# A change to a kernel

A Trainium2 kernel in raw Bass. Each change is traced through the code before it is run; then its result is given, and at the end why.

## The inputs

From the reference program:

~~~python
D_MODEL = 1024
BATCH = 1
SEQ = 1024
DEPTH = 2
DEC_BATCH = 8
DEC_SEQ = 8
PAST_LEN = 4096
PAGE_SIZE = 128
N_META = 16
W_A = D_MODEL // 4
W_B = D_MODEL // 4
W_C = D_MODEL // 2
D_MIX = W_A + W_B + W_C
H_A = 4
BW_A = W_A // H_A
CONV_W = 4
LRU_C = 8.0
HD_B = 64
H_B = W_B // HD_B
LORA_W = 32
LORA_A = 32
GN_EPS = 64e-5
H_C = 8
V_DIM = W_C // H_C
NOPE_DIM = 64
ROPE_DIM = 32
Q_RANK = D_MODEL // 4
KV_RANK = D_MODEL // 4
ROPE_THETA = 10000.0
Q_BLOCK = 128
ATTN_SCALE = (NOPE_DIM + ROPE_DIM) ** -0.5
DN_ALPHA = (2 * DEPTH) ** 0.25
DN_BETA = (8 * DEPTH) ** -0.25
_SEG = (W_A, W_A, W_B, W_B, Q_RANK, KV_RANK, ROPE_DIM, W_C)
D_IN = sum(_SEG)
SPLIT_IDX = tuple(int(i) for i in np.cumsum(_SEG)[:-1])
F32 = jnp.float32
NEG_INF = -1e30
kernel_name = 'hymba_rglru_rwkv7_mla_step'
~~~

The reference program's inputs, by name, type and shape:

~~~text
x_prompt: float32 [1, 1024, 1024]
x_sample: float32 [8, 8, 1024]
cache_ckv: float32 [2, 320, 128, 256]
cache_krope: float32 [2, 320, 128, 32]
state_conv: float32 [2, 8, 3, 256]
state_lru: float32 [2, 8, 256]
state_shift: float32 [2, 8, 256]
state_wkv: float32 [2, 8, 4, 64, 64]
page_table: int32 [8, 32]
meta_tokens: float32 [16, 1024]
w_in: float32 [2, 1024, 2080]
conv_w: float32 [2, 4, 256]
conv_b: float32 [2, 256]
lru_wr: float32 [2, 4, 64, 64]
lru_br: float32 [2, 256]
lru_wi: float32 [2, 4, 64, 64]
lru_bi: float32 [2, 256]
lru_lambda: float32 [2, 256]
rk_mix: float32 [2, 5, 256]
rk_wr: float32 [2, 256, 256]
rk_wk: float32 [2, 256, 256]
rk_wv: float32 [2, 256, 256]
rk_w0: float32 [2, 256]
rk_w1: float32 [2, 256, 32]
rk_w2: float32 [2, 32, 256]
rk_a0: float32 [2, 256]
rk_a1: float32 [2, 256, 32]
rk_a2: float32 [2, 32, 256]
rk_kk: float32 [2, 256]
rk_ka: float32 [2, 256]
rk_rk: float32 [2, 4, 64]
rk_gn_g: float32 [2, 256]
rk_gn_b: float32 [2, 256]
q_norm: float32 [2, 256]
kv_norm: float32 [2, 256]
w_uq: float32 [2, 256, 768]
w_uk: float32 [2, 256, 8, 64]
w_uv: float32 [2, 256, 8, 64]
w_out: float32 [2, 1024, 1024]
ln_g: float32 [2, 1024]
ln_b: float32 [2, 1024]
~~~

## The kernel

This version passes the check below. Parts that the changes do not touch are left out, as marked.

~~~python
from contextlib import ExitStack
import numpy as np
import concourse.bass as bass
from concourse import mybir
F32 = mybir.dt.float32
I32 = mybir.dt.int32
U32 = mybir.dt.uint32
ALU = mybir.AluOpType
ACT = mybir.ActivationFunctionType
AX = mybir.AxisListType.X
P = 128
DEPTH = 2
D = 1024
DK = D // P
N_META, SEQ = 16, 1024
TP = N_META + SEQ
NB, TS = 8, 8
NS = NB * TS
T = TP + NS
NG = 3
G = T // NG
GP = TP - 2 * G
# ... lines 23 to 28 left out
H_C, NOPE, ROPE, VD = 8, 64, 32, 64
R = 256
PAGE, N_PAGES, N_POOL = 128, 32, 320
PAST = PAGE * N_PAGES
SCALE = (NOPE + ROPE) ** -0.5
ALPHA = (2 * DEPTH) ** 0.25
NEG = -1e30
Z_TILES = ["ua0", "ua1", "kr", "ckv0", "ckv1", "cq0", "cq1", "ub0", "ub1",
           "g0", "g1", "g2", "g3", "g4", "g5", "g6", "g7"]
Z_W = [64 if z == "kr" else P for z in Z_TILES]
Z_AT = [sum(Z_W[:i]) for i in range(len(Z_W))]
Z_COLS = sum(Z_W)
Z_LOADS = [0, 5, 10, 15, 17]
N_ZL = len(Z_LOADS) - 1
CH = 32
RT_P = -(-TP // P)
RT = RT_P + NB * CH // P
RROWS = RT * P
RS0 = RT_P * P
PF = {}
for _n, _w in (("conv_w", 2 * CW), ("conv_b", 2), ("br", 2), ("bi", 2), ("lam", 2), ("mix", 10),
# ... lines 50 to 57 left out
C_NEW = C_ROW + RT
# ... lines 59 to 62 left out
def constants():
# ... lines 64 to 75 left out
    for n, m in enumerate(sq):
# ... lines 77 to 87 left out
    c[:, C_ROW:C_ROW + RT] = held.reshape(RT, P).T
# ... lines 89 to 97 left out
def carve(work, *shapes):
    at, out = 0, []
    for shape in shapes:
        n = int(np.prod(shape))
# ... lines 102 to 112 left out
def par(m, name, n):
    a = PF[name][0] + n
    return m.pfs[:, a:a + 1]
def at(work, start, *shape):
    return carve(work[:, start:start + int(np.prod(shape))], shape)[0]
X_AT = 9216
W_AT = (26678, 21558)
# ... lines 120 to 128 left out
def decoder(nc, consts, xT, x_tok, w_z, lru_w, pf, prow, lnrow, sconv, slru, sshift,
            swkv, rk_w, rk_w1, rk_w2, wuq, wuk, wukT, wuv, w_out, cache_ckv,
            cache_kr, pages_at, xres, o_ckv, o_kr, o_conv, o_lru, o_shift, o_wkv):
    ctx = ExitStack()
    with ctx:
        m = Memory()
        m.consts, m.xT, m.x_tok, m.w_z, m.lru_w, m.pf, m.prow, m.lnrow = \
            consts, xT, x_tok, w_z, lru_w, pf, prow, lnrow
        m.sconv, m.slru, m.sshift, m.swkv, m.rk_w, m.rk_w1, m.rk_w2, m.wuq = \
            sconv, slru, sshift, swkv, rk_w, rk_w1, rk_w2, wuq
        m.wuk, m.wukT, m.wuv, m.w_out, m.cache_ckv, m.cache_kr, m.pages_at = \
            wuk, wukT, wuv, w_out, cache_ckv, cache_kr, pages_at
# ... lines 141 to 153 left out
        m.psum = ctx.enter_context(nc.psum_tensor("psum", [P, 8, 512], F32))
        m.bank = [m.psum[:, i, :] for i in range(8)]
# ... lines 156 to 159 left out
        m.ckv = sb("ckv", [P, 2, T])
# ... lines 161 to 164 left out
        m.work = sb("work", [P, WORK])
        m.qrr = m.work[:, WORK - H_C * NS:WORK]
        m.qrep = [m.ub[:, :, 1:1 + 2 * H_C * NS],
                  m.work[:, WORK - 5 * H_C * NS:WORK - H_C * NS].rearrange("p (c n) -> p c n", c=2)]
        m.pages = sb("pages", [P, NB * N_PAGES // KEYS], U32)
        pages_in = sb("pages_in", [P, NB * N_PAGES // KEYS], I32)
        m.s_const = sem("s_const", False)
        m.s_x0 = [sem(f"s_x0_{c}", False) for c in range(4)]
        m.pages_in = pages_in
        m.s_ub = sem("s_ub", False)
        for layer in range(DEPTH):
            m.layer = layer
            for build in BLOCKS:
                build(nc, m)
            lo, hi = min(m.layer_sems), max(m.layer_sems)
# ... lines 180 to 189 stand in the diff
    m.s_ld = sem("s_ld2")
    s_par = sem("s_par")
    s_z = sem("s_z")
    s_ze = sem("s_ze")
    s_aux = sem("s_aux")
    s_auxe = sem("s_auxe")
    s_xc = sem("s_xc")
    s_lam = sem("s_lam")
    s_c8 = sem("s_c8")
    s_tanh = sem("s_tanh")
    s_sq = sem("s_sq")
    s_exp = sem("s_exp")
    s_m2 = sem("s_m2")
    s_mult = sem("s_mult")
    s_dve = sem("s_dve1")
# ... lines 205 to 210 left out
    UA = CX + TP + NB * (CX + TS)
    xT = at(m.work, X_AT, DK, T)
    xc, r_sb, i_sb, th, slru, lam, c8, hend, shift, shend = carve(
        m.work[:, 0:X_AT], (2, T), (2, T), (2, T), (2, T), (2, NB), (8, 2), (2, 2), (2, 1 + NB), (2, NB), (2, 1 + NB))
    ua, lru_w, root = carve(m.work[:, X_AT + DK * T:W_AT[1]], (2, UA), (2, 2, P), (2, G))
    mixed, ub, ckv, cq, kr = m.mixed, m.ub, m.ckv, m.cq, m.kr
# ... lines 217 to 220 left out
    aux = m.bank[6:8]
    sq = {"ckv": mixed[:, 4:6, :], "cq": mixed[:, 2:4, :]}
    one = const[:, C_ONE * P:(C_ONE + 1) * P]
    N_PAR = 16 * 6
    def span(g):
        return slice(g * G, (g + 1) * G)
    def smp(x):
        return x[:, TP:T].rearrange("p (s t) -> p s t", s=NB)
    with nc.Block() as block:
        @block.sync
        def _(sp):
# ... lines 232 to 245 left out
            sp.dma_start(lru_w, m.lru_w[layer]).then_inc(s_par, 16)
# ... lines 247 to 255 left out
            sp.wait_ge(s_ze, Z_TILES.index("ub1") + 1)
# ... lines 257 to 267 left out
            sp.wait_ge(s_xc, 2)
# ... lines 269 to 275 left out
            sp.dma_start(m.o_ckv[layer], ckv[:, :, :]).then_inc(s_out, 16)
# ... lines 277 to 282 left out
        def _(pool):
# ... lines 284 to 289 left out
            pool.wait_ge(s_ze, Z_TILES.index("ub1") + 1)
# ... lines 291 to 296 left out
        def _(pe):
            def product(i, n, k):
                g = max(j for j in range(N_ZL) if Z_LOADS[j] <= i)
                lo = Z_AT[i] - Z_AT[Z_LOADS[g]]
                rows = slice(64, P) if Z_TILES[i] == "kr" else slice(0, P)
                return nc.tensor.matmul(zb[i % 2][n][rows, 0:G], z_weights(m, g)[:, k, lo:lo + Z_W[i]],
                                        xT[:, k, span(n)], start=k == 0, stop=k == DK - 1)
            for job, i in Z_JOBS:
                if job == "z" and layer == 0 and i < 2:
                    for k in range(DK if i == 0 else 0):
                        if k % 2 == 0:
                            pe.wait_ge(m.s_x0[k // 2], 32)
                        for j in range(2):
                            for n in range(NG):
                                last = product(j, n, k)
                            if k == DK - 1:
                                last.then_inc(s_z, 1)
                elif job == "z":
                    if layer == 0 and i == 2:
                        pe.wait_ge(m.s_const, 48)
                    if i in Z_LOADS[1:]:
                        pe.wait_ge(s_w[Z_LOADS.index(i)], 16)
                    if i >= 2:
                        pe.wait_ge(s_ze, i - 1)
                    for n in range(NG):
                        for k in range(DK):
                            last = product(i, n, k)
# ... lines 324 to 334 stand in the diff
                        pe.wait_ge(s_auxe, AUX_AT[job, i] + n - 1)
                        pe.wait_ge(s_sq, i + 1)
                        nc.tensor.matmul(aux[(AUX_AT[job, i] + n) % 2][:, 0:G], one,
                                         sq[("ckv", "cq")[i]][:, 0, span(n)], start=True, stop=True).then_inc(s_aux, 1)
        @block.scalar
        def _(act):
            act.wait_ge(s_par, N_PAR)
            nc.scalar.activation(lam[:, 0, :], m.pfs[:, PF["lam"][0]:PF["lam"][0] + 2], ACT.Abs).then_inc(s_lam, 1)
            act.wait_ge(s_lam, 1)
            nc.scalar.activation(lam[:, 1, :], lam[:, 0, :], ACT.Exp, scale=-1.0).then_inc(s_lam, 1)
            act.wait_ge(s_c8, 1)
            nc.scalar.activation(lam[:, 3, :], lam[:, 2, :], ACT.Ln).then_inc(s_lam, 1)
            for job, i in Z_JOBS:
                name = Z_TILES[i]
                if job == "z":
                    act.wait_ge(s_z, i + 1)
                    bank = zb[i % 2]
                    b = int(name[-1]) if name != "kr" else 0
                    for n in range(NG):
                        src = bank[n][:, 0:G]
                        w = G if n < 2 else GP
                        if name[0] == "g":
                            if (n, i) == (0, Z_TILES.index("g6")):
                                act.wait_ge(s_m2, 2)
                            last = nc.scalar.activation(mixed[:, b, span(n)], src, ACT.Silu)
                        elif name == "kr":
                            last = nc.scalar.copy(kr[64:P, span(n)], bank[n][64:P, 0:G])
                        elif name[:-1] in sq:
                            if (name, n) == ("ckv1", 0):
                                act.wait_ge(s_kr, 1)
                            nc.scalar.copy({"cq": cq, "ckv": ckv}[name[:-1]][:, b, span(n)], src)
                            last = nc.scalar.activation(sq[name[:-1]][:, b, span(n)], src, ACT.Square)
                        else:
                            if (layer, name, n) == (0, "ub0", 0):
                                act.wait_ge(m.s_ub, 1)
                            to, off, smpl = (ua, CX, ua_s[b][:, :, CX:CX + TS]) if name[:2] == "ua" else \
                                            (ub, 1, ub_s[b][:, :, 0:TS])
                            last = nc.scalar.copy(to[:, b, off + n * G:off + n * G + w], src[:, 0:w])
                            if n == 2:
# ... lines 374 to 383 stand in the diff
                    for b in range(2):
                        nc.scalar.activation(th[:, b, :], r_sb[:, b, :], ACT.Tanh,
                                             scale=c8[:, 1, b:b + 1]).then_inc(s_tanh, 1)
                if job == "exp":
                    act.wait_ge(s_tanh, 2)
                    for b in range(2):
                        nc.scalar.activation(r_sb[:, b, :], r_sb[:, b, :], ACT.Exp,
                                             scale=c8[:, 0, b:b + 1]).then_inc(s_exp, 1)
                if job == "root":
                    for b in range(2):
                        act.wait_ge(s_m2, b + 1)
                        nc.scalar.activation(th[:, b, :], th[:, b, :], ACT.Sqrt).then_inc(s_mult, 1)
                if job == "norm":
                    for n in range(NG):
                        k = NG * i + n
                        act.wait_ge(s_aux, AUX_AT[job, i] + n + 1)
                        if k >= 2:
                            act.wait_ge(s_root, k - 1)
                        nc.scalar.activation(root[:, k % 2, :], aux[(AUX_AT[job, i] + n) % 2][:, 0:G], ACT.Sqrt,
                                             scale=1.0 / R, bias=const[:, C_EPS:C_EPS + 1]).then_inc(s_auxe, 1)
        @block.vector
        def _(dve):
# ... lines 406 to 426 left out
            for b in range(2):
                dve.wait_ge(s_ze, b + 1)
                for tap in range(CW):
                    w = par(m, "conv_w", 2 * tap + b)
                    for out, src in ((xc[:, b, 0:TP], ua[:, b, tap:tap + TP]),
                                     (smp(xc[:, b, :]), ua_s[b][:, :, tap:tap + TS])):
                        if tap == 0:
                            ins = nc.vector.tensor_scalar(out, src, w, par(m, "conv_b", b), ALU.mult, ALU.add)
# ... lines 435 to 438 left out
                ins.then_inc(s_xc, 1)
# ... lines 440 to 447 left out
            for b in range(2):
                dve.wait_ge(s_exp, b + 1)
                link(nc.vector.tensor_tensor(mixed[:, 6 + b, :], r_sb[:, b, :], r_sb[:, b, :], ALU.mult))
                nc.vector.scalar_tensor_tensor(th[:, b, :], mixed[:, 6 + b, :], 1.0, th[:, b, :], ALU.add,
                                               ALU.mult).then_inc(s_m2, 1)
                link(nc.vector.tensor_tensor(i_sb[:, b, :], i_sb[:, b, :], xc[:, b, :], ALU.mult))
            def normalise(i):
                x, gain = (ckv, "kvn") if i == 0 else (cq, "qn")
                for n in range(NG):
                    k = NG * i + n
                    dve.wait_ge(s_auxe, AUX_AT["norm", i] + n + 1)
                    link(nc.vector.reciprocal(root[:, k % 2, :], root[:, k % 2, :]))
                    for b in range(2):
                        last = nc.vector.scalar_tensor_tensor(x[:, b, span(n)], x[:, b, span(n)],
                                                              par(m, gain, b), root[:, k % 2, :], ALU.mult, ALU.mult)
                    last.then_inc(s_root, 1)
            for i, name in enumerate(("ckv", "cq")):
                dve.wait_ge(s_ze, Z_TILES.index(name + "1") + 1)
                nc.vector.tensor_tensor(sq[name][:, 0, :], sq[name][:, 0, :], sq[name][:, 1, :], ALU.add).then_inc(s_sq, 1)
                normalise(i)
            for b in range(2):
                dve.wait_ge(s_mult, b + 1)
                a, bb = r_sb[:, b, :], i_sb[:, b, :]
# ... lines 471 to 478 left out
                link(nc.vector.tensor_tensor_scan(xc[:, b, :], a, bb, 0.0, ALU.mult, ALU.add))
                nc.vector.tensor_copy(hend[:, b, 0:1], xc[:, b, TP - 1:TP])
                nc.vector.tensor_copy(hend[:, b, 1:1 + NB].rearrange("p (s o) -> p s o", o=1),
                                      smp(xc[:, b, :])[:, :, TS - 1:TS]).then_inc(s_h, 1)
            for b in range(2):
                dve.wait_ge(s_ze, Z_TILES.index("g0") + b + 1)
                nc.vector.tensor_tensor(mixed[:, b, :], mixed[:, b, :], xc[:, b, :], ALU.mult)
SOLVE = ["prod", "n2", "z1", "z2", "z3", "mid", "zf", "wu", "wt"]
BESIDE = {
    "prod": [("low", 1, 0), ("read", -1, 0), ("proj", 1, 0), ("norm", -2, 0)],
    "n2": [("proj", 1, 1), ("lora", 1, 0), ("write", -1, 0)],
    "z1": [("read", -1, 1), ("proj", 1, 2), ("decay", 1, 0), ("centre", -2, 0)],
    "z2": [("write", -1, 1), ("sums", 1, 0), ("finish", -2, 0)],
    "z3": [("read", -1, 2), ("keys_norm", 1, 0)],
    "mid": [("write", -1, 2), ("gate", -2, 0), ("unit", 1, 0)],
    "zf": [("read", -1, 3), ("keys_decay", 1, 0)],
    "wu": [("write", -1, 3), ("flip", 1, 0), ("out", -1, 0)],
    "wt": [("bonus", 1, 0), ("mix", 2, 0)]}
# ... lines 497 to 504 stand in the diff
        RWKV_ORDER += [(_n, _t + _d, _k) for _n, _d, _k in [(_s, 0, 0)] + BESIDE[_s] if 0 <= _t + _d < RT]
        RWKV_ORDER += [("early", _e, 0) for _e in EARLY.get((_t, _s), [])]
VAL_TILES = [(t * P, min(P, TP - t * P)) for t in range(RT_P)]
PAIR_AT = RT_P * H_C * VD + 2 * T
def prompt_keys(m):
    return carve(m.work, (RT_P, H_C * VD), (2, 2, T))
def early_bank(m, e):
    return m.bank[2 + e % 2]
def rwkv_weights(m):
    w = Memory()
    w.rkw, w.w1, w.w2 = carve(m.work[:, X_AT + DK * T:], (2, 3, WA), (2, 2 * LORA), (2, WA))
    w.prow, w.s_in = carve(m.work[:, W_AT[1] + 8 * Z_COLS - 8 * Z_AT[Z_LOADS[-2]]:W_AT[0]], (7, WA), (NB, 2, HD))
    return w
def rwkv_block(nc, m):
    sem, layer, const = m.sem, m.layer, m.const
# ... lines 520 to 545 left out
    s_pow = {k: sem("s_pow_" + k) for k in ("n2", "n4", "n8")}
    s_turn = {k: sem("s_turn_" + k) for k in ("n2", "n4", "z3")}
# ... lines 548 to 567 left out
    s_j, s_ja = sem("s_j"), sem("s_ja")
    s_v, s_ve = sem("s_v"), sem("s_ve")
# ... lines 570 to 572 left out
    (du, xm, tw, r_sb, k_sb, wa, sg, logd, dec, kk, sqj, bbkm, rk, btkt, rt) = carve(
        m.work[:, 0:X_AT + DK * T], (2, P), (3, 2, P), (2, P), (WA,), (WA,), (2 * WA,), (WA,), (WA,), (4, WA), (WA,),
        (WA,), (2, WA), (WA,), (2, WA), (WA,))
    (wl, s_out, s_run, gnb, rest, v_sb, ss, sc4, na, bk, bv, pc, net, nd, z, n2, n2t, n4, n4t, n8, zt, mid, wu, wt, u,
# ... lines 577 to 580 left out
    pw, val, kt = prompt_weights(m), *prompt_keys(m)
    fm, X = carve(m.work[:, X_AT + DK * T + 2262:], (2, 2, 4 * P), (2, H_B, P))
    ident = const[:, 0:P]
    LOGD = 0.5 * float(np.exp(-0.5))
# ... lines 585 to 605 left out
    def chunk(t, c):
        return t * C4 + c if t < RT_P else NP_CH + (t - RT_P) * C4 + c
    def steps(t):
        if t >= RT_P:
# ... lines 610 to 622 left out
    with nc.Block() as block:
        @block.sync
        def _(sp):
# ... lines 626 to 628 left out
            sp.dma_start(pw.wuv, m.wuv[layer]).then_inc(m.s_wuv, 16)
            sp.wait_ge(s_state, steps_to(RT) + 1)
# ... lines 631 to 633 left out
        def _(pool):
# ... lines 635 to 638 left out
            def norm(t, _):
                pool.wait_ge(s_var, t + 1)
                nc.gpsimd.tensor_tensor(mv[:, :, 3], mv[:, :, 2], half, ALU.pow).then_inc(s_gr, 1)
            run({"keys_norm": keys_norm, "norm": norm})
        @block.tensor
        def _(pe):
# ... lines 645 to 671 left out
            def sums(t, _):
                pe.wait_ge(s_sg, t + 1)
                pe.wait_ge(s_rkve, 3 * t + 3)
                for i, c in enumerate((C_MI, C_MS, C_GT)):
# ... lines 676 to 681 left out
            def flip(t, _):
# ... lines 683 to 685 left out
                for hf in range(2):
                    for i, x in enumerate((na[:, t % 2, 0], rt, btkt[:, 0], btkt[:, 1])):
# ... lines 688 to 690 left out
            def prod(t, _):
# ... lines 692 to 703 left out
                last.then_inc(s_pe["prod"], 1)
# ... lines 705 to 710 left out
            def squares(t, _):
# ... lines 712 to 715 left out
                small(t, bank[5], X[:, t % 2], nd).then_inc(s_pe["n2"], 1)
# ... lines 717 to 722 left out
                last.then_inc(s_pe["n2"], 1)
            def z1(t, _):
                pe.wait_ge(s_turn["n2"], t + 1)
                pe.wait_ge(s_pow["n2"], t + 1)
                small(t, bank[5], n2t, n2).then_inc(s_pe["z1"], 1)
                pe.wait_ge(s_x, 3 * t + 3)
                pe.wait_ge(s_akv, t + 1)
                small(t, bank[6], n2, z[:, 0]).then_inc(s_pe["z1"], 1)
# ... lines 731 to 744 left out
            def zf(t, _):
                pe.wait_ge(s_mid, t + 1)
                pe.wait_ge(s_z, 4 * t + 3)
                small(t, bank[6], mid, z[:, 3]).then_inc(s_pe["zf"], 1)
            def wus(t, _):
# ... lines 750 to 756 left out
                last.then_inc(s_pe["wu"], 1)
            def wts(t, _):
                pe.wait_ge(s_wu, t + 1)
                for hf in range(2):
                    last = nc.tensor.transpose(bank[6][:, hf * P:(hf + 1) * P], wu[:, t % 2, hf, 0:P], ident)
                last.then_inc(s_pe["wt"], 1)
            def read(t, k):
# ... lines 764 to 769 left out
                if t < RT_P:
# ... lines 771 to 785 left out
            def write(t, k):
# ... lines 787 to 793 left out
                for i, c in enumerate(steps(t)[k]):
# ... lines 795 to 816 left out
            def gate(t, _):
                pe.wait_ge(s_on, t + 1)
                pe.wait_ge(s_lo2e, min(t + 4, RT))
# ... lines 820 to 822 left out
            def early(e, _):
                if e == 0:
                    pe.wait_ge(s_x, 3 * RT - 1)
                    pe.wait_ge(m.s_wk, 16)
                if e >= 2:
                    pe.wait_ge(s_ja, min(e - 1, N_KP))
                if e >= N_KP + 2:
                    pe.wait_ge(s_ve, e - 1 - N_KP)
                if e < N_KP:
                    for k in range(2):
                        last = nc.tensor.matmul(early_bank(m, e)[:, 0:G], pw.wuk[:, k, 0:2 * NOPE],
                                                m.ckv[:, k, e * G:(e + 1) * G], start=k == 0, stop=k == 1)
                    last.then_inc(s_j, 1)
                    return
                if e == N_KP:
                    pe.wait_ge(m.s_wuv, 16)
                lo, n = VAL_TILES[e - N_KP]
                for k in range(2):
                    last = nc.tensor.matmul(early_bank(m, e)[0:n, :], m.ckv[:, k, lo:lo + n], pw.wuv[:, k, :],
                                            start=k == 0, stop=k == 1)
                last.then_inc(s_v, 1)
# ... lines 844 to 847 left out
            run({"low": low, "proj": proj, "lora": lora, "sums": sums, "flip": flip, "prod": prod, "n2": squares,
                 "z1": z1, "z2": z2, "z3": z3, "mid": middle, "zf": zf, "wu": wus, "wt": wts, "read": read,
                 "write": write, "out": out, "gate": gate, "early": early})
        @block.scalar
        def _(act):
            bank = m.bank
            def low(t, _):
                act.wait_ge(s_lo1, t + 1)
                nc.scalar.activation(tw[0:LORA, 0, :], bank[7][0:LORA, 0:P], ACT.Tanh)
                nc.scalar.copy(tw[0:LORA, 1, :], bank[7][LORA:2 * LORA, 0:P]).then_inc(s_lo1e, 1)
            def proj(t, n):
# ... lines 859 to 864 left out
                if n == 1:
                    nc.scalar.copy(r_sb, bank[3][:, 0:WA]).then_inc(s_rkve, 1)
                if n == 2:
                    if t >= 3:
                        act.wait_ge(s_o2, t - 2)
                    nc.scalar.copy(v_sb[:, t % 3], bank[2][:, 0:WA]).then_inc(s_rkve, 1)
# ... lines 871 to 875 left out
            def sums(t, _):
# ... lines 877 to 884 left out
                for i, (src, sign) in enumerate(((bank[2][:, 0:WA], -1.0), (bank[2][:, 0:WA], 1.0),
# ... lines 886 to 889 left out
            def flip(t, _):
                for hf in range(2):
# ... lines 892 to 894 left out
                    nc.scalar.copy(fm[:, t % 2, hf, :], bank[(7, 2)[hf]]).then_inc(s_fle, 1)
# ... lines 896 to 903 left out
            def take(name, after, to, done):
                def stage(t, _):
                    act.wait_ge(s_pe[name], after(t))
                    nc.scalar.copy(flat(to), bank[5][:, 0:P]).then_inc(done, 1)
                return stage
            first_of_two = lambda t: 2 * t + 1
            def squares(t, _):
                act.wait_ge(s_pe["n2"], 2 * t + 1)
                nc.scalar.copy(flat(n2), bank[5][:, 0:P]).then_inc(s_pow["n2"], 1)
                act.wait_ge(s_pe["n2"], 2 * t + 2)
                nc.scalar.copy(na[:, t % 2, 1], bank[6][:, 0:WA]).then_inc(s_akv, 1)
            def wus(t, _):
                act.wait_ge(s_pe["wu"], t + 1)
                if t >= 2:
                    act.wait_ge(s_u, steps_to(t - 1))
                nc.scalar.copy(flat(wu[:, t % 2]), bank[5]).then_inc(s_wu, 1)
            def wts(t, _):
# ... lines 921 to 923 left out
                nc.scalar.copy(wt[:, t % 2], bank[6][:, 0:WA]).then_inc(s_wte, 1)
            def out(t, _):
# ... lines 926 to 928 left out
                nc.scalar.copy(ob.rearrange("p (f b j) -> p b f j", f=2, b=2),
                               m.psum[:, 0:2, P:2 * P].rearrange("p b (f j) -> p b f j", f=2)).then_inc(s_ob, 1)
            def centre(t, _):
# ... lines 932 to 934 left out
                for h in range(H_B):
                    last = nc.scalar.activation(heads(xh)[:, h], heads(ob)[:, h], ACT.Identity, scale=mv[:, h, 3:4],
                                                bias=nb[:, h:h + 1])
                last.then_inc(s_xh, 1)
            def early(e, _):
                if e < N_KP:
                    act.wait_ge(s_j, e + 1)
                    for n in range(2):
                        last = nc.scalar.copy(kt[0:NOPE, 0, n, e * G:(e + 1) * G],
                                              early_bank(m, e)[n * NOPE:(n + 1) * NOPE, 0:G])
                    last.then_inc(s_ja, 1)
                    return
                act.wait_ge(s_v, e - N_KP + 1)
                n = VAL_TILES[e - N_KP][1]
                nc.scalar.copy(val[0:n, e - N_KP, :], early_bank(m, e)[0:n, :]).then_inc(s_ve, 1)
            act.wait_ge(s_ld, N_LD)
            run({"low": low, "proj": proj, "lora": lora, "sums": sums, "flip": flip, "bonus": bonus_, "n2": squares,
                 "z1": take("z1", first_of_two, n4, s_pow["n4"]), "z2": take("z2", first_of_two, n8, s_pow["n8"]),
                 "mid": take("mid", lambda t: t + 1, mid, s_mid), "wu": wus, "wt": wts, "out": out, "centre": centre,
                 "early": early})
        @block.vector
        def _(dve):
# ... lines 957 to 971 left out
            def mix(t, _):
# ... lines 973 to 977 left out
                for j, i in enumerate((0, 2, 3)):
# ... lines 979 to 1006 left out
            def keys_decay(t, _):
# ... lines 1008 to 1010 left out
                if t >= 2:
                    dve.wait_ge(s_pe["wu"], t - 1)
                nc.vector.scalar_tensor_tensor(na[:, t % 2, 0], kk, -1.0, dec[:, 2], ALU.mult, ALU.mult)
                nc.vector.tensor_tensor(rt, r_sb, dec[:, 0], ALU.mult)
# ... lines 1015 to 1019 left out
            def bonus_(t, _):
                link(nc.vector.tensor_tensor(rk, r_sb, bbkm[:, 1], ALU.mult))
# ... lines 1022 to 1025 left out
            def prod(t, _):
                dve.wait_ge(s_pe["prod"], t + 1)
# ... lines 1028 to 1047 left out
            def squares(t, _):
                dve.wait_ge(s_pow["n2"], t + 1)
                turned(n2t, n2, s_turn["n2"])
            def z1(t, _):
# ... lines 1052 to 1054 left out
                add(0, "z1", 2 * t + 2)
# ... lines 1056 to 1063 left out
            def zf(t, _):
                add(3, "zf", t + 1)
            def read(t, k):
# ... lines 1067 to 1070 left out
                nc.vector.tensor_tensor(
                    u[r].rearrange("p f (b j) -> p b f j", b=2),
                    m.psum[r, 0:2, 0:P].rearrange("p b (f j) -> p b f j", f=2),
                    wu[r, t % 2, :, P:2 * P].rearrange("p f (b j) -> p b f j", b=2), ALU.add).then_inc(s_u, 1)
            def write(t, k):
# ... lines 1076 to 1078 left out
                if t >= RT_P:
                    c = (t - RT_P) * C4
# ... lines 1081 to 1094 left out
            def norm(t, _):
# ... lines 1096 to 1114 left out
            def gate(t, _):
                dve.wait_ge(s_of, t + 1)
                for k in range(2):
                    src = bank[7][:, k * P:(k + 1) * P]
                    if t < RT_P:
# ... lines 1120 to 1122 left out
                    else:
                        lo = TP + (t - RT_P) * C4 * TS
                        y_ = m.mixed[:, 2 + k, lo:lo + C4 * TS].rearrange("p (s t) -> p s t", t=TS)
# ... lines 1126 to 1128 left out
            def early(e, _):
                if e == 0:
                    dve.wait_ge(s_fl, 2 * RT)
# ... lines 1132 to 1138 left out
            for j, i in enumerate((1, 4)):
# ... lines 1140 to 1145 left out
            nc.vector.tensor_copy(gnb, bank[4][:, 0:2 * P:P])
            run({"mix": mix, "decay": decay, "keys_norm": keys_norm, "unit": unit, "keys_decay": keys_decay,
                 "bonus": bonus_, "prod": prod, "n2": squares, "z1": z1, "z2": z2, "z3": z3, "zf": zf, "read": read,
                 "write": write, "norm": norm, "centre": centre, "finish": finish, "gate": gate, "early": early})
Q_TILES = [(t * P, min(P, TP - t * P)) for t in range(RT_P)]
N_FULL = TP // P
LAST = TP - N_FULL * P
PAIRS = H_C // 2
T_ORDER = [7, 0, 6, 1, 5, 2, 4, 3]
STEPS = [(p, t) for p in range(PAIRS - 1) for t in T_ORDER] + [(PAIRS - 1, N_FULL)] + \
        [(PAIRS - 1, t) for t in T_ORDER]
N_STEP = len(STEPS)
FIRST = [N_FULL * p + (p == PAIRS - 1) for p in range(PAIRS)] + [N_STEP]
UNITS_P = [1 if t == N_FULL else 2 for _, t in STEPS]
CHUNKS = [[(0, c) for c in range(N_FULL + 1)] if t == N_FULL else [(h, c) for h in range(2) for c in range(t + 1)]
# ... lines 1161 to 1167 stand in the diff
    if _p + 1 < PAIRS:
        PIECES += [(_s, 0, "q", _h, 0), (_s, 1, "q", _h, 1), (_s + 1, 0, "q", _h, 2), (_s + 1, 1, "lat", _h, 0),
                   (_s + 3, 1, "q", _h + 1, 0), (_s + 4, 0, "q", _h + 1, 1), (_s + 4, 1, "q", _h + 1, 2),
                   (_s + 5, 0, "lat", _h + 1, 0), (_s + 5, 1, "k", _p + 1, 0), (_s + 6, 0, "k", _p + 1, 1),
                   (_s + 6, 1, "k", _p + 1, 2)]
    if _p >= 1:
        PIECES += [(_s + 2, 0, "rt", _p - 1, 0), (_s + 2, 1, "norm", _p - 1, 0), (_s + 3, 0, "norm", _p - 1, 1)]
PIECES += [(FIRST[PAIRS - 1] + 3, 1, "turn8", 0, 0), (N_STEP, 1, "rt", PAIRS - 1, 0),
# ... lines 1176 to 1181 stand in the diff
ON_DVE = [sum(1 for x in JOBS[:j] if x[0] in ("q", "norm", "turn8")) for j in range(len(JOBS) + 1)]
def prompt_weights(m):
    w = Memory()
    w.wuk, w.wuq, w.wuv = carve(m.work[:, PW_AT:], (2, H_C * NOPE), (2, H_C, P), (2, H_C * VD))
    return w
def prompt_block(nc, m):
    sem, layer, const = m.sem, m.layer, m.const
    s_wq, s_wk, s_wuv = m.s_wq, m.s_wk, m.s_wuv
    s_wt = sem("s_wt")
    m.s_pg = [sem(f"s_pg{i}") for i in range(RING)]
    s_v = sem("s_v")
    s_ve = sem("s_ve")
    s_krc = sem("s_krc")
    s_j = sem("s_j")
    s_ja = sem("s_ja")
    s_jd = sem("s_jd")
# ... lines 1198 to 1209 left out
    wuq, wuk, wuv = pw.wuq, pw.wuk, pw.wuv
    val, kt, qt, pr, pT, rope_t, q8, q8r, o8, turned, mx, sm, rsum, rinv, rs8 = carve(
        m.work[:, 0:WUKT_AT], (RT_P, H_C * VD), (2, 2, T), (2, 2, T),
        (2, 2 * N_FULL * P), (2, 2 * N_FULL * P), (G,), (2, H_C * LAST), (H_C * LAST,), (H_C * VD,), (P,), (4,), (1,),
# ... lines 1214 to 1219 left out
    ckv, cq, kr = m.ckv, m.cq, m.kr
    def span(g):
        return slice(g * G, (g + 1) * G)
# ... lines 1223 to 1228 left out
    def bank_of(j):
        return m.bank[START_BANK[j] if j < len(START) else 7]
# ... lines 1231 to 1236 left out
    with nc.Block() as block:
        @block.sync
        def _(sp):
            sp.dma_start(wukT[0:NOPE], m.wukT[layer]).then_inc(s_wt, 16)
            sp.wait_ge(s_ja, ON_ACT[JOBS.index(("lat", H_C - 1, 0)) + 1])
# ... lines 1242 to 1251 left out
        def _(pool):
            pool.wait_ge(s_j, JOBS.index(("k", PAIRS - 1, 2)) + 1)
            gather(pool, m, 0)
        @block.tensor
        def _(pe):
            def free(j):
                if j < len(START):
                    return
                done = j
                if ON_ACT[done]:
                    pe.wait_ge(s_ja, ON_ACT[done])
                if ON_DVE[done]:
                    pe.wait_ge(s_jd, ON_DVE[done])
            def q_part(j, h, g):
                free(j)
                for k in range(2):
                    last = nc.tensor.matmul(bank_of(j)[:, 0:G], wuq[:, k, h, :], cq[:, k, span(g)],
                                            start=k == 0, stop=k == 1)
                last.then_inc(s_j, 1)
            def k_part(j, p, g):
                free(j)
                for k in range(2):
                    last = nc.tensor.matmul(bank_of(j)[:, 0:G], wuk[:, k, 2 * p * NOPE:2 * (p + 1) * NOPE],
                                            ckv[:, k, span(g)], start=k == 0, stop=k == 1)
                last.then_inc(s_j, 1)
            def lat(j, h, _):
# ... lines 1278 to 1280 left out
                pe.wait_ge(s_ja, ON_ACT[JOBS.index(("q", h, 2)) + 1])
# ... lines 1282 to 1290 left out
            def norm(j, p, half):
# ... lines 1292 to 1302 left out
            KINDS = {"q": q_part, "k": k_part, "lat": lat, "rt": sums_turned, "norm": norm, "turn8": turn8}
            def job(j):
                KINDS[JOBS[j][0]](j, *JOBS[j][1:])
            def scores(i, u):
# ... lines 1307 to 1310 left out
                for b, a, w in parts(i):
                    if t == N_FULL:
                        for k in range(2):
                            nc.tensor.matmul(m.bank[b][:, 0:w], q8[:, k, :], ckv[:, k, a:a + w],
# ... lines 1315 to 1321 left out
            def turn(i, g):
# ... lines 1323 to 1326 left out
                for n, (u, c) in enumerate(GROUPS[i][g]):
# ... lines 1328 to 1331 left out
            def weigh(i, lo, hi):
                p, t = STEPS[i]
                if lo == 0 and i >= 1:
                    pe.wait_ge(s_oe, i)
                for c in range(lo, hi):
                    if t == N_FULL:
                        w = min(P, TP - c * P)
                        pe.wait_ge(s_pte, groups_to(i) + c // 4 + 1)
                        last = nc.tensor.matmul(m.bank[6], pT[0:w, i % 2, c * P:(c + 1) * P], val[0:w, c, :],
                                                start=c == 0, stop=c == t)
                    else:
                        pe.wait_ge(s_pte, groups_to(i) + (t + 1 + c) // 4 + 1)
                        for u in range(2):
                            n = u * (t + 1) + c
                            last = nc.tensor.matmul(m.bank[6][u * VD:(u + 1) * VD, 0:P],
                                                    val[:, c, (2 * p + u) * VD:(2 * p + u + 1) * VD],
                                                    pT[:, i % 2, n * P:(n + 1) * P], start=c == 0, stop=c == t)
# ... lines 1349 to 1369 stand in the diff
                n_g = len(GROUPS[i - 1]) if 1 <= i <= N_STEP else 0
                n_c = STEPS[i - 2][1] + 1 if i >= 2 else 0
                for g in range(min(2, n_g)):
                    turn(i - 1, g)
                if n_c:
                    weigh(i - 2, 0, (n_c + 1) // 2)
                for g in range(2, min(3, n_g)):
                    turn(i - 1, g)
                if n_c > 1:
                    weigh(i - 2, (n_c + 1) // 2, n_c)
                for g in range(3, n_g):
                    turn(i - 1, g)
                if (i, 1) in JOB_AT:
                    job(JOB_AT[i, 1])
        @block.scalar
        def _(act):
            def q_part(j, h, g):
                nc.scalar.copy(qt[0:NOPE, h // 2 % 2, h % 2, span(g)], bank_of(j)[0:NOPE, 0:G]).then_inc(s_ja, 1)
            def k_part(j, p, g):
                for u in range(2):
                    last = nc.scalar.copy(kt[0:NOPE, p % 2, u, span(g)], bank_of(j)[u * NOPE:(u + 1) * NOPE, 0:G])
                last.then_inc(s_ja, 1)
            def lat(j, h, _):
                both = bank_of(j)[:, 0:2 * (NS + LAST)].rearrange("p (k n) -> p k n", k=2)
                nc.scalar.copy(q8[:, :, h * LAST:(h + 1) * LAST], both[:, :, 0:LAST])
                for k in range(2):
                    last = nc.scalar.copy(m.qlat[:, k, :, h * TS:(h + 1) * TS],
                                          both[:, k, LAST:LAST + NS].rearrange("p (b t) -> p b t", b=NB))
                last.then_inc(s_ja, 1)
            def sums_turned(j, p, _):
                nc.scalar.copy(rT, bank_of(j)[0:2 * N_FULL, 0:P]).then_inc(s_ja, 1)
            KINDS = {"q": q_part, "k": k_part, "lat": lat, "rt": sums_turned}
            def job(j):
                if JOBS[j][0] in KINDS:
                    act.wait_ge(s_j, j + 1)
                    KINDS[JOBS[j][0]](j, *JOBS[j][1:])
            def soften(i, u):
                p, t = STEPS[i]
                act.wait_ge(s_max, units_to(i) + u + 1)
                total = rs8[:, 0:1] if t == N_FULL else rsum[:, p % 2, 2 * t + u:2 * t + u + 1]
                nc.scalar.activation(pr[:, i % 2, u * N_FULL * P:u * N_FULL * P + keys(i)], scores_of(i, u), ACT.Exp,
                                     bias=mx[:, 2 * (i % 2) + u:2 * (i % 2) + u + 1], scale=SCALE,
                                     accum_out=total).then_inc(s_p, 1)
            def take(i, g):
                at = groups_to(i) + g
                c = GROUPS[i][g]
                act.wait_ge(s_pt, at + 1)
# ... lines 1417 to 1424 stand in the diff
                    soften(i, 0)
                for g in range(min(2, n_g)):
                    take(i - 1, g)
                if (i, 0) in JOB_AT:
                    job(JOB_AT[i, 0])
                if i < N_STEP and UNITS_P[i] == 2:
                    soften(i, 1)
                for g in range(2, n_g):
                    take(i - 1, g)
                if (i, 1) in JOB_AT:
                    job(JOB_AT[i, 1])
        @block.vector
        def _(dve):
            chain = [0]
            def link(ins):
                chain[0] += 1
                ins.then_inc(s_dve, 1)
                dve.wait_ge(s_dve, chain[0])
            def q_part(j, h, g):
                n = slice(C_ROPE + g * G, C_ROPE + (g + 1) * G)
                to = qt[64:96, h // 2 % 2, h % 2, span(g)]
                nc.vector.tensor_tensor(to, bank_of(j)[64:96, 0:G], const[64:96, n], ALU.mult)
                if ON_DVE[j]:
                    dve.wait_ge(s_jd, ON_DVE[j])
                link(nc.vector.tensor_tensor(rope_t[64:96], bank_of(j)[96:P, 0:G], const[96:P, n], ALU.mult))
                nc.vector.tensor_tensor(to, to, rope_t[64:96], ALU.add).then_inc(s_jd, 1)
                if g == NG - 1:
                    dve.wait_ge(s_jd, ON_DVE[j + 1])
# ... lines 1453 to 1456 left out
            def norm(j, p, half):
                last = max(i for i, x in enumerate(STEPS) if x[0] == p and x[1] // 4 == half)
                dve.wait_ge(s_oe, last + 1)
                y = m.mixed[:, 4 + p, 4 * half * P:4 * (half + 1) * P]
                nc.vector.tensor_tensor(y, y, bank_of(j), ALU.mult).then_inc(s_jd, 1)
            def turn8(j, a, b):
# ... lines 1463 to 1468 left out
                last.then_inc(s_jd, 1)
            KINDS = {"q": q_part, "norm": norm, "turn8": turn8}
            def job(j):
                if JOBS[j][0] in KINDS:
                    dve.wait_ge(s_j, j + 1)
                    KINDS[JOBS[j][0]](j, *JOBS[j][1:])
            def totals(p):
                last = max(i for i, x in enumerate(STEPS) if x[0] == p)
# ... lines 1477 to 1500 left out
            for j in range(N_KP, len(START)):
                job(j)
            for i in slots():
                for a in range(2):
                    if (i, a) in JOB_AT and JOBS[JOB_AT[i, a]][0] == "rt":
                        totals(JOBS[JOB_AT[i, a]][1])
# ... lines 1507 to 1514 left out
                if (i, 0) in JOB_AT:
                    job(JOB_AT[i, 0])
                if i >= 2:
                    finish(i - 2)
                if (i, 1) in JOB_AT:
                    job(JOB_AT[i, 1])
# ... lines 1521 to 1530 left out
TURN_AT = {_j: _i for _i, _j in enumerate(TURNS)}
# ... lines 1532 to 1543 left out
def sample_block(nc, m):
# ... lines 1545 to 1576 left out
    pT = m.ckv[:, :, 0:KEYS * P].rearrange("p i (j n) -> p i j n", j=KEYS)
    wuv = m.kr[:, 0:2 * H_C * VD].rearrange("p (k n) -> p k n", k=2)
# ... lines 1579 to 1586 left out
    ckv, kr = m.ckv, m.kr
# ... lines 1588 to 1591 left out
    with nc.Block() as block:
        @block.sync
        def _(sp):
            sp.dma_start(wuv, m.wuv[layer]).then_inc(s_wv, 16)
# ... lines 1596 to 1612 left out
        def _(pe):
            pe.wait_ge(s_krl, 1)
            for u in range(NU):
                own = m.bank[6][:, u * 2 * TS:(u + 1) * 2 * TS]
                for k in range(2):
                    nc.tensor.matmul(own, qlat[:, k, P * u:P * (u + 1)], ckv[:, k, tokens(u)], start=k == 0, stop=False)
# ... lines 1619 to 1621 left out
            for u in range(NU):
                for k in range(2):
                    last = nc.tensor.transpose(
                        m.bank[4 + u // 2][0:2 * TS, (u % 2) * R + k * P:(u % 2) * R + (k + 1) * P],
                        ckv[:, k, tokens(u)], ident)
# ... lines 1627 to 1699 left out
            for h in range(H_C):
# ... lines 1701 to 1703 left out
                for k in range(2):
                    last = nc.tensor.matmul(m.bank[h % 2][j:j + VD, 0:NS], wuv[:, k, h * VD:(h + 1) * VD],
# ... lines 1706 to 1708 left out
        def _(act):
            act.wait_ge(s_ownk, 1)
            for i in range(2):
                nc.scalar.copy(newk[0:2 * TS, 2 * i:2 * i + 2, :].rearrange("p u r -> p (u r)"),
                               m.bank[4 + i][0:2 * TS, :]).then_inc(s_ownk, 1)
            act.wait_ge(s_ownm, 2)
            for u in range(NU):
                nc.scalar.activation(pown[:, u, :], pown[:, u, :], ACT.Exp, bias=negm[:, u:u + 1], scale=SCALE,
                                     accum_out=lrun[:, u:u + 1]).then_inc(s_owne, 1)
            act.wait_ge(s_ownp, 1)
            nc.scalar.copy(powT[0:2 * TS, :, :].rearrange("p u n -> p (u n)"), m.bank[4][0:2 * TS, :]).then_inc(s_ownk, 1)
            def exps(n):
# ... lines 1721 to 1724 left out
                nc.scalar.activation(pr.rearrange("p (j a n) -> p a j n", j=KEYS, a=SW),
                                     m.psum[:, 0:SW, 0:KEYS * CH].rearrange("p a (j n) -> p a j n", j=KEYS), ACT.Exp,
                                     bias=neg, scale=SCALE, accum_out=lsum[:, n:n + 1]).then_inc(s_e, 1)
                nc.scalar.activation(alpha[:, n:n + 1], before(n), ACT.Exp, bias=neg, scale=-1.0).then_inc(s_al, 1)
            def turned(n):
                for h in range(2):
# ... lines 1731 to 1733 left out
                    nc.scalar.copy(pT[:, n % 2, 4 * h:4 * h + 4, :].rearrange("p j n -> p (j n)"),
                                   m.bank[4 + h]).then_inc(s_tne, 1)
            def final(u):
                for k in range(2):
                    act.wait_ge(s_tn, TURN_AT["final", u, k] + 1)
                    for s in range(2):
                        last = nc.scalar.copy(olat[:, k, :, (2 * u + s) * TS:(2 * u + s + 1) * TS],
# ... lines 1741 to 1744 left out
            for i in range(2):
                nc.scalar.copy(O[:, 2 * i:2 * i + 2, :].rearrange("p u r -> p (u r)"), m.bank[6 + i]).then_inc(s_o0, 1)
# ... lines 1747 to 1818 left out
TOK_TILES = [(t * P, min(P, T - t * P)) for t in range(-(-T // P))]
def output_block(nc, m):
# ... lines 1821 to 1844 left out
    def store(sp, t):
        lo, n = TOK_TILES[t]
        sp.wait_ge(s_hn, t + 1)
        sp.dma_start(m.xres[layer + 1, lo:lo + n, :], h[0:n, t % 2, :]).then_inc(s_st[t % 2], 16)
    with nc.Block() as block:
        @block.sync
        def _(sp):
            for t, (lo, n) in enumerate(TOK_TILES):
                if t >= 2:
                    sp.wait_ge(s_ye, t - 1)
                sp.dma_start(xin[0:n, t % 2, :], source[lo:lo + n, :]).then_inc(s_x[t % 2], 16)
# ... lines 1856 to 1867 left out
        def _(pe):
            def transposes(t):
                lo, n = TOK_TILES[t]
# ... lines 1871 to 1879 left out
            for t, (lo, n) in enumerate(TOK_TILES):
                if t >= 2:
                    pe.wait_ge(s_ye, t - 1)
                for half in range(2):
                    pe.wait_ge(s_wo[half], 16)
                    for k in range(DK):
                        last = nc.tensor.matmul(yb[t % 2][half][0:n, :], m.mixed[:, k, lo:lo + n],
# ... lines 1887 to 1893 left out
        def _(act):
            for t, (lo, n) in enumerate(TOK_TILES if more else []):
                for half in range(2):
                    act.wait_ge(s_tr, 2 * t + half + 1)
                    nc.scalar.copy(xT[:, 4 * half:4 * half + 4, lo:lo + n],
# ... lines 1899 to 1901 left out
        def _(pool):
            for t, (lo, n) in enumerate(TOK_TILES):
# ... lines 1904 to 1910 left out
        def _(dve):
# ... lines 1912 to 1917 left out
            for t, (lo, n) in enumerate(TOK_TILES):
# ... lines 1919 to 1941 left out
def kernel(**inputs):
# ... lines 1943 to 1957 left out
    ua, ga, ub, gb, cq, ckv, kr, gc = [_np.arange(a, b) for a, b in zip(seg[:-1], seg[1:])]
    swap = _np.concatenate([_np.arange(ROPE // 2, ROPE), _np.arange(ROPE // 2)])
    cols = _np.concatenate([ua, kr, kr[swap], ckv, cq, ub, ga, gb, gc])
    head = _np.concatenate([_np.arange(NOPE + ROPE), NOPE + swap])
    qcols = _np.concatenate([h * (NOPE + ROPE) + head for h in range(H_C)])
    def lru(i):
        w = _np.zeros((P, 2, 2, P), f32)
        for g, name in enumerate(("lru_wr", "lru_wi")):
# ... lines 1966 to 1978 left out
    arrays = {
# ... lines 1980 to 1983 left out
        "lru_w": stack(lru),
# ... lines 1985 to 1998 left out
        "wuv": stack(lambda i: rows(x["w_uv"][i].reshape(R, -1))),
# ... lines 2000 to 2016 left out
    ckv = r["o_ckv"].transpose(0, 3, 2, 1).reshape(L, T, R)
# ... lines 2018 to 2024 left out
    p_ckv, s_ckv = split(ckv)
# ... lines 2026 to 2028 left out
~~~

## The check

Each version is built for the chip and then run in the instruction-level simulator with its race detector on. The run must end, and the outputs must be finite and agree with the reference within bounds. A version can fail by a data race, a semaphore race, a deadlock, NaN or inf, wrong values, a read of memory that it has not written, or a refusal by the build. The simulator fills memory that was never written with NaN and refuses most reads of bytes that still belong to an earlier tile.

## Change 1, to the kernel above

~~~diff
--- before.py
+++ after.py
@@ -180,10 +180,11 @@
             assert sorted(m.layer_sems) == list(range(lo, hi + 1))
             nc.sync.sem_clear(range(lo, hi + 1))
             nc.all_engine_barrier(sem_only=True)
-Z_JOBS = [("z", 0), ("z", 1), ("z", 2), ("z", 3), ("gate", 0), ("gate", 1), ("tanh", 0), ("exp", 0),
-          ("z", 4), ("z", 5), ("norm", 0), ("z", 6), ("z", 7), ("norm", 1), ("root", 0)] + \
-         [("z", i) for i in range(8, len(Z_TILES))]
-AUX_AT = {("gate", 0): 0, ("gate", 1): 6, ("norm", 0): 12, ("norm", 1): 15}
+Z_JOBS = [("z", 0), ("z", 1), ("z", 2), ("z", 3), ("gate", 0), ("z", 4), ("gate", 1), ("z", 5), ("gate", 2),
+          ("z", 6), ("gate", 3), ("z", 7), ("gate", 4), ("z", 8), ("gate", 5), ("tanh", 0), ("exp", 0),
+          ("z", 9), ("norm", 0), ("z", 10), ("norm", 1), ("root", 0)] + \
+         [("z", i) for i in range(11, len(Z_TILES))]
+AUX_AT = {("norm", 0): 12, ("norm", 1): 15}
 def project_block(nc, m):
     sem, layer, const = m.sem, m.layer, m.const
     s_w = [None] + [sem(f"s_w{i}") for i in range(1, N_ZL)]
@@ -324,11 +325,12 @@
                     last.then_inc(s_z, 1)
                 if job == "gate":
                     pe.wait_ge(s_par, N_PAR)
-                    pe.wait_ge(s_xc, i + 1)
-                    for n in range(6):
-                        if AUX_AT[job, i] + n >= 2:
-                            pe.wait_ge(s_auxe, AUX_AT[job, i] + n - 1)
-                        nc.tensor.matmul(aux[n % 2][:, 0:G], lru_w[:, n // 3, i, :], xc[:, i, span(n % 3)],
+                    b = i // 3
+                    pe.wait_ge(s_xc, b + 1)
+                    for n in range(2 * (i % 3), 2 * (i % 3) + 2):
+                        if 6 * b + n >= 2:
+                            pe.wait_ge(s_auxe, 6 * b + n - 1)
+                        nc.tensor.matmul(aux[n % 2][:, 0:G], lru_w[:, n // 3, b, :], xc[:, b, span(n % 3)],
                                          start=True, stop=True).then_inc(s_aux, 1)
                 if job == "norm":
                     for n in range(NG):
@@ -374,10 +376,11 @@
                                 last = nc.scalar.copy(smpl, src[:, GP:G].rearrange("p (s t) -> p s t", s=NB))
                     last.then_inc(s_ze, 1)
                 if job == "gate":
-                    for n in range(6):
-                        act.wait_ge(s_aux, AUX_AT[job, i] + n + 1)
-                        nc.scalar.activation((r_sb, i_sb)[n // 3][:, i, span(n % 3)], aux[n % 2][:, 0:G],
-                                             ACT.Sigmoid, bias=par(m, ("br", "bi")[n // 3], i)).then_inc(s_auxe, 1)
+                    b = i // 3
+                    for n in range(2 * (i % 3), 2 * (i % 3) + 2):
+                        act.wait_ge(s_aux, 6 * b + n + 1)
+                        nc.scalar.activation((r_sb, i_sb)[n // 3][:, b, span(n % 3)], aux[n % 2][:, 0:G],
+                                             ACT.Sigmoid, bias=par(m, ("br", "bi")[n // 3], b)).then_inc(s_auxe, 1)
                 if job == "tanh":
                     act.wait_ge(s_c8, 6)
                     act.wait_ge(s_auxe, 12)
@@ -497,8 +500,8 @@
 FRONT = [("mix", 0), ("low", 0), ("proj", 0), ("proj", 1), ("proj", 2), ("lora", 0), ("decay", 0), ("sums", 0),
          ("keys_norm", 0), ("unit", 0), ("keys_decay", 0), ("flip", 0), ("bonus", 0)]
 RWKV_ORDER = [(f, 0, k) for f, k in FRONT] + [("mix", 1, 0)]
-EARLY = {(RT - 1, "zf"): [0], (RT - 1, "wu"): [1], (RT, "prod"): [2, 3], (RT, "n2"): [4, 5], (RT, "wu"): [6, 7],
-         (RT + 1, "prod"): [8, 9], (RT + 1, "z1"): [10, 11]}
+EARLY = {(RT, "prod"): [0], (RT, "n2"): [1], (RT, "wu"): [2], (RT + 1, "prod"): [3], (RT + 1, "z1"): [4]}
+N_EARLY = 5
 N_KP = NG
 for _t in range(RT + 2):
     for _s in SOLVE:
@@ -1161,7 +1164,7 @@
           for _, t in STEPS]
 GROUPS = [[c[a:a + 4] for a in range(0, len(c), 4)] for c in CHUNKS]
 START = [("k", 0, 0), ("k", 0, 1), ("k", 0, 2), ("q", 0, 0), ("q", 0, 1), ("q", 0, 2), ("q", 1, 0), ("q", 1, 1), ("q", 1, 2)]
-START_BANK = [2, 3, 2, 4, 5, 6, 0, 1, 3]
+START_BANK = [2, 3, 2, 0, 1, 4, 5, 6, 3]
 PIECES = [(2, 0, "lat", 0, 0), (2, 1, "lat", 1, 0)]
 for _p in range(PAIRS):
     _h, _s = 2 * (_p + 1), FIRST[_p]
@@ -1176,6 +1179,7 @@
            (N_STEP + 1, 0, "norm", PAIRS - 1, 1), (N_STEP + 1, 1, "norm", PAIRS - 1, 0)]
 PIECES.sort(key=lambda x: (x[0], x[1]))
 JOBS = START + [x[2:] for x in PIECES]
+FIRST_Q = START.index(("q", 0, 2)) + 1
 FIRST_LAT = min(j for j, x in enumerate(JOBS) if x[0] == "lat")
 JOB_AT = {x[0:2]: len(START) + j for j, x in enumerate(PIECES)}
 ON_ACT = [sum(1 for x in JOBS[:j] if x[0] in ("q", "k", "lat", "rt")) for j in range(len(JOBS) + 1)]
@@ -1349,21 +1353,32 @@
                 if hi == t + 1:
                     last.then_inc(s_o, 1)
             pe.wait_ge(s_wq, 32)
-            for j in range(N_KP, len(START)):
-                job(j)
+            for n, t in enumerate(range(N_EARLY - N_KP, RT_P)):
+                if n < len(START) - N_KP:
+                    job(N_KP + n)
+                if n >= 2:
+                    pe.wait_ge(s_ve, t - 1)
+                lo, w = VAL_TILES[t]
+                for k in range(2):
+                    last = nc.tensor.matmul(m.bank[(2, 7)[t % 2]][0:w, :], ckv[:, k, lo:lo + w], wuv[:, k, :],
+                                            start=k == 0, stop=k == 1)
+                last.then_inc(s_v, 1)
             pe.wait_ge(s_krc, 2)
             pe.wait_ge(s_ve, len(Q_TILES))
             for i in slots():
                 if i < N_STEP:
                     p = STEPS[i][0]
                     if i == FIRST[p]:
-                        ready = max(j for j, x in enumerate(JOBS) if x[0] in ("q", "k") and
+                        ready = FIRST_Q if p == 0 else max(j for j, x in enumerate(JOBS) if x[0] in ("q", "k") and
                                     x[1] // (1 if x[0] == "k" else 2) == p) + 1
                         pe.wait_ge(s_ja, ON_ACT[ready])
                         pe.wait_ge(s_jd, ON_DVE[ready])
                         if p == 1:
                             pe.wait_ge(s_krc, 3)
                     for u in range(UNITS_P[i]):
+                        if i == 0 and u == 1:
+                            pe.wait_ge(s_ja, ON_ACT[len(START)])
+                            pe.wait_ge(s_jd, ON_DVE[len(START)])
                         scores(i, u)
                 if (i, 0) in JOB_AT:
                     job(JOB_AT[i, 0])
@@ -1417,8 +1432,12 @@
                 w = min(P, TP - c[-1][1] * P)
                 nc.scalar.copy(pT[0:w, i % 2, 4 * g * P:(4 * g + len(c)) * P],
                                m.bank[4 + at % 2][0:w, 0:len(c) * P]).then_inc(s_pte, 1)
-            for j in range(N_KP, len(START)):
-                job(j)
+            for n, t in enumerate(range(N_EARLY - N_KP, RT_P)):
+                if n < len(START) - N_KP:
+                    job(N_KP + n)
+                act.wait_ge(s_v, t + 1)
+                w = VAL_TILES[t][1]
+                nc.scalar.copy(val[0:w, t, :], m.bank[(2, 7)[t % 2]][0:w, :]).then_inc(s_ve, 1)
             for i in slots():
                 n_g = len(GROUPS[i - 1]) if 1 <= i <= N_STEP else 0
                 if i < N_STEP:
~~~

### Trace

1. The hunks in order.
- `Z_JOBS` and `AUX_AT`: the two gate jobs of six products become six of two, spread between z 3 and z 9; tanh and exp follow gate 5; norm 0 follows z 9 and norm 1 follows z 10. The ("gate", i) keys go.
- PE and ACT gate bodies: `b = i // 3`, counts `6 * b + n`; aux banks 6 and 7, `s_aux`, `s_auxe`.
- `EARLY`: 12 early pieces become 5, placed later; banks 2 and 3; `N_EARLY = 5`.
- `START_BANK`: jobs 3 to 8 move to banks 0, 1, 4, 5, 6, 3.
- `FIRST_Q`, and PE in the prompt block: value tiles 2 to 8 interleaved with START jobs, in banks 2 and 7; readiness for slot 0 split by unit.
- ACT in the prompt block: the matching copies into `val`, raising `s_ve`.

2. Gate counts. Gate 0 has b=0, n=0,1; gate 2 has n=4,5; gate 3 has b=1, n=0,1; gate 5 has n=4,5. Indices 6b+n run 0 to 11 once each. PE index 2 waits `s_auxe` 1, index 7 waits 6, index 11 waits 10: each the release of the use two earlier. Bank `n % 2` has the parity of 6b+n, and norm starts at 12 with bank 0. ACT waits `6 * b + n + 1`. tanh's `s_auxe` 12 is met exactly after gate 5. `lru_w[:, n // 3, b, :]` and the ACT destination cover both gates and all three spans.

3. Can the new interleave lock PE against ACT? Both walk the same `Z_JOBS`. PE at z 4 waits `s_ze` 3, at z 5 waits 4, which ACT gives at z 3, before gate 0. Gate 0 needs `s_xc` 1 and gate 3 needs `s_xc` 2, which DVE gives after `s_ze` 1 and 2. At z 9 PE waits `s_ze` 8, from ACT's z 7. Then norm 0 needs `s_sq` 1; DVE reaches it after `s_exp` 2, and ACT issues exp before z 9. ACT norm 1 at k=3 waits `s_root` 2, given by `normalise(0)`. No cycle.

4. ACT reaches ckv1 and ub0 earlier; could `s_kr` or `m.s_ub` now depend on exp? The producers are left out. `s_kr` cannot come after `normalise(0)`, since that needs norm 0, which follows z 4 in the old order too. Nothing printed ties either to exp.

5. Does moving gates and norms clobber the squares? `sq["cq"]` is `mixed[:, 2:4]`, and g2 (z 11) is the first gate tile to write there. ACT passes all of norm 1, after its `s_aux` waits, before z 11. g0 and g1 write `mixed[:, 0]` and `mixed[:, 1]`. g6 keeps its `s_m2` 2 wait. The weights brought in after `s_xc` 2 take 1536+128+512 = 2176 columns from X_AT + DK*T, while `ua` is 2*1131 = 2262 wide, so `lru_w` is not under them even though gates now run later. DVE overwrites xc only after `s_mult`, downstream of tanh and every gate product. Closed.

6. Early pieces. e=0,1,2 are key products in banks 2, 3, 2; e=3,4 are value tiles 0 and 1 in banks 3 and 2. PE e=3 waits `s_ja` 2 and e=4 waits 3, matching those banks' previous readers. Each is issued no earlier than before, and (RT+1, "z1") lies inside `range(RT + 2)`. The DVE `early` body is partly left out; its printed wait is at e == 0, which remains.

7. Do the counts carry into the prompt block? START jobs begin at j=3 with `s_j >= 4`, and the old PE waited `s_ve` 9 though only the earlier block raised it. So sem names persist within the layer, and `s_v` and `s_ve` enter at 2. Trips: n=0 is job 3 and tile 2, ACT waiting `s_v` 3; n=2 is job 5, then `s_ve` 3 before tile 4 reuses bank 2 from tile 2; n=5 is job 8 and tile 7; n=6 is tile 8 alone, w=16, with `s_ve` 7 (tile 6 copied). ACT raises `s_ve` to 9, and PE's `pe.wait_ge(s_ve, len(Q_TILES))` is met. ACT and PE use the same order, so no lock.

8. First use of the banks in this block. Old job 8 wrote bank 3 without a printed wait on the earlier block's ACT read of early piece 11 in bank 3; that passed, so the block end must order engines, and bank 2 (e=4) and bank 7 are equally released. Tiles use only 2 and 7; jobs use 0, 1, 4, 5, 6, 3; disjoint. Bank 7's next writer is the lat job at slot 2, after `s_ve` 9. ACT and DVE read a q bank in different quadrants (0:64 against 64:128), which the Trainium skill's PSUM page allows.

9. Is the weaker readiness enough? The conditional parses as `FIRST_Q if p == 0 else (max(...) + 1)`. FIRST_Q is 6, so `ON_ACT[6]` = 6 and `ON_DVE[6]` = 3: all keys of pair 0 and head 0's queries. Step 0 is t=7 with two units; unit 0 needs head 0. Banks 0 and 1 (jobs 3, 4) are drained by these waits. Before unit 1, `ON_ACT[9]` = 9 and `ON_DVE[9]` = 6 cover head 1 and banks 4, 5, 6, 3; bank 2 is free by `s_ve` 9. The score bank map is left out; turns use 4 and 5, weigh 6, jobs 7, leaving 0 to 3, two banks of 512 for each 1024-key unit, which fits unit 0 in 0 and 1.

10. `wuv` is now read in the prompt block. Its load is awaited at e=3 by PE, which issues later tiles after it. Could something overwrite it? sp loads `wukT` at once, and WUKT_AT and PW_AT are left out; `wuq` and `wuk` of the same carve are still read by later jobs, but `wuv` lies after them, so the layout is not proved here. The pool gather waits on the last k job in `s_j`, which PE issues after all tiles; the Trainium skill's TensorE page says matmuls complete in program order, so that covers the reads.

11. Weighing. No printed line gives a fault. The riskiest new access is the score matmul of unit 0 in slot 0, closed by `pe.wait_ge(s_ja, ON_ACT[ready])` and `pe.wait_ge(s_jd, ON_DVE[ready])` with ready 6. Remaining doubt lies in the left-out layout of `wukT` and in the producers of `s_kr` and `m.s_ub`. The forecast is a pass.

Verdict before the run: it passes the check (chance of passing: 80 in 100).

### Result

The version passed the check.

## Why change 1 passed

A near version failed with a data race:

~~~text
PsumBankConflict: PSUM bank conflict (core 0): PE WRITE(psum) and the earlier DVE READ(psum) both use PSUM bank 0, partitions 64-95, and nothing orders them: the earlier instruction is DVE instruction #724 and engine PE is only synchronized with DVE instructions through #721.
Prior Instruction I-8695 : DVE TensorTensor wait:S[s_j]>=7 out=[dt.float32@work_set+2045328:[[31800, 32], [1, 368]]] in=[dt.float32@psum_set+262144:[[4096, 32], [1, 368]], dt.float32@const_sb_set+148544:[[2303, 32], [1, 368]]] op=AluOpType.mult 
[cut]
~~~

From that version to this one:

~~~diff
--- before.py
+++ after.py
@@ -1165,5 +1165,5 @@
 GROUPS = [[c[a:a + 4] for a in range(0, len(c), 4)] for c in CHUNKS]
 START = [("k", 0, 0), ("k", 0, 1), ("k", 0, 2), ("q", 0, 0), ("q", 0, 1), ("q", 0, 2), ("q", 1, 0), ("q", 1, 1), ("q", 1, 2)]
-START_BANK = [2, 3, 2, 4, 5, 6, 0, 1, 3]
+START_BANK = [2, 3, 2, 0, 1, 4, 5, 6, 3]
 PIECES = [(2, 0, "lat", 0, 0), (2, 1, "lat", 1, 0)]
 for _p in range(PAIRS):
~~~

The easiest place to break was the earlier start of the first score matmuls. In slot 0 PE now waits only for `ready = FIRST_Q if p == 0`. `FIRST_Q` is 6, so `ON_ACT[6]` is 6 and `ON_DVE[6]` is 3: START jobs 3, 4 and 5 are drained, jobs 6, 7 and 8 are not. The wait on `ON_DVE[len(START)]`, which is 6, comes only before unit 1.

Unit 0 is safe only if its banks were last read by jobs those first waits cover. `START_BANK = [2, 3, 2, 0, 1, 4, 5, 6, 3]` gives banks 0 and 1 to jobs 3 and 4.

The near version kept `[2, 3, 2, 4, 5, 6, 0, 1, 3]`, so job 6, `("q", 1, 0)`, used bank 0. Its message names a DVE multiply with `wait:S[s_j]>=7`, the wait `dve.wait_ge(s_j, j + 1)` of job 6, reading bank 0, partitions 64-95. PE is synchronized only through #721, while that read is #724. The PE instruction is cut from the text; it is likely the unit 0 score matmul.

The message gives the rule: two engines on one bank and partitions need an order. The PSUM page of the Trainium skill agrees. In the kernel before the change, PE waited for all of pair 0's queries before any score, which protected the old banks.

The trace in hindsight. The forecast was right. Step 9 decided it: banks 0 and 1 belong to jobs 3 and 4, which `ON_DVE[6]` = 3 covers. Two items are false. The first is in step 1: "jobs 3 to 8 move to banks 0, 1, 4, 5, 6, 3". Only jobs 3 to 7 move; job 8 has bank 3 in both lists. The second is in step 8: bank 7's next writer is not the lat job at slot 2 but job 9, `("q", 2, 0)`, which `PIECES` places in slot 0; it too comes after `pe.wait_ge(s_ve, len(Q_TILES))`, so the conclusion stands. Step 9 reached the score banks by elimination, since the map is left out; the near version's message confirms a PE write to bank 0. Steps 4, 5, 8 and 10 leaned on left-out lines or on the passing kernel: the producers of `s_kr` and `m.s_ub`, the weight loads, the block boundary, the `wukT` layout. The pass shows no fault from these in the simulator; a chip was not run.

To carry over. When a wait before the first of several units is weakened to cover only some producers, check that every PSUM bank that unit writes was last read by a producer the weaker count still covers.
